# A change to a kernel

A Trainium2 kernel in Tile. Each change is traced through the code before it is run; then its result is given, and at the end why.

## The inputs

From the reference program:

~~~python
D_MODEL = 1024
BATCH = 1
SEQ = 4096
DEPTH = 1
CHUNK = 64
N_LEFT_CHUNKS = 8
BAND = (N_LEFT_CHUNKS + 1) * CHUNK
MIX_WIDTH = D_MODEL
ATTN_WIDTH = MIX_WIDTH // 2
HEAD_DIM = 64
N_HEADS = ATTN_WIDTH // HEAD_DIM
REL_CLIP = 256
POOL_WIDTH = MIX_WIDTH - ATTN_WIDTH
POOL_WINDOWS = (2, 4, 8, 16)
N_POOL_GROUPS = len(POOL_WINDOWS)
POOL_GROUP = POOL_WIDTH // N_POOL_GROUPS
IN_WIDTH = 3 * ATTN_WIDTH + POOL_WIDTH + MIX_WIDTH
EPS = 1e-6
NEG_INF = -1e30
kernel_name = "hybrid_chunk_attn_pool_block"
_drawn_inputs = setup_inputs
def setup_inputs(seed: int = 0) -> dict:
    key = jax.random.key(seed)
    ks = jax.random.split(key, 12)
    f32 = jnp.float32
    x = jax.random.normal(ks[0], (BATCH, SEQ, D_MODEL), f32)
    c = jax.random.normal(ks[1], (BATCH, D_MODEL), f32)
    norm_g = 1.0 + 0.02 * jax.random.normal(ks[2], (DEPTH, D_MODEL), f32)
    w_ada = 0.5 * D_MODEL ** -0.5 * jax.random.normal(ks[3], (DEPTH, D_MODEL, 3 * D_MODEL), f32)
    b_ada = 0.02 * jax.random.normal(ks[4], (DEPTH, 3 * D_MODEL), f32)
    w_in = D_MODEL ** -0.5 * jax.random.normal(ks[5], (DEPTH, D_MODEL, IN_WIDTH), f32)
    q_norm_g = 1.0 + 0.02 * jax.random.normal(ks[6], (DEPTH, HEAD_DIM), f32)
    k_norm_g = 1.0 + 0.02 * jax.random.normal(ks[7], (DEPTH, HEAD_DIM), f32)
    rel_bias = 0.5 * jax.random.normal(ks[8], (DEPTH, N_HEADS, 2 * REL_CLIP + 1), f32)
    w_pool = POOL_GROUP ** -0.5 * jax.random.normal(ks[9], (DEPTH, N_POOL_GROUPS, POOL_GROUP, POOL_GROUP), f32)
    pool_scale = 1.0 + 0.02 * jax.random.normal(ks[10], (DEPTH, POOL_WIDTH), f32)
    w_out = MIX_WIDTH ** -0.5 * jax.random.normal(ks[11], (DEPTH, MIX_WIDTH, D_MODEL), f32)
    return {"x": x, "c": c, "norm_g": norm_g, "w_ada": w_ada, "b_ada": b_ada,
            "w_in": w_in, "q_norm_g": q_norm_g, "k_norm_g": k_norm_g,
            "rel_bias": rel_bias, "w_pool": w_pool, "pool_scale": pool_scale,
            "w_out": w_out}
def setup_inputs(seed=0):
    import zlib
    import numpy as np
    out = dict(_drawn_inputs(seed))
    spreads = {}
    factors = {'norm_g': 7.117,
     'b_ada': 3.612,
     'q_norm_g': 8.0,
     'k_norm_g': 8.0,
     'rel_bias': 6.399,
     'pool_scale': 8.0}
    for name, (base, spread) in spreads.items():
        noise = np.random.default_rng([zlib.crc32(name.encode()), seed]).standard_normal(out[name].shape)
        drawn = base * np.exp(spread * noise) if base else spread * noise
        out[name] = __import__('jax').numpy.asarray(drawn.astype(out[name].dtype))
    for name, factor in factors.items():
        out[name] = (out[name] * factor).astype(out[name].dtype)
    return out
~~~

## The kernel

This version passes the check below.

~~~python
from contextlib import ExitStack
import numpy as np
import concourse.bass as bass
import concourse.tile as tile
from concourse import mybir
from concourse._compat import with_exitstack
from concourse.masks import make_identity
F32 = mybir.dt.float32
F32R = mybir.dt.float32r
BF16 = mybir.dt.bfloat16
I32 = mybir.dt.int32
AF = mybir.ActivationFunctionType
ALU = mybir.AluOpType
AX = mybir.AxisListType
PSUM = bass.MemoryType.PSUM
DRAM = bass.MemoryType.DRAM
P = 128
D = 1024
S = 4096
KT = D // P
SG = 512
NSG = S // SG
NB = SG // P
H = 8
HD = 64
HP = 4
WIN = 640
LOOK = 1
RLB = 2
EPS = 1e-6
NEG = 1e30
C_C, C_NG, C_BA, C_PS, C_GQ, C_GK, C_END = 0, 8, 16, 40, 44, 45, 46
def merge(*lists):
    items = []
    for n, l in enumerate(lists):
        for i, f in enumerate(l):
            items.append(((i + 0.5) / len(l), n, i, f))
    items.sort(key=lambda t: t[:3])
    for t in items:
        t[3]()
@with_exitstack
def block_kernel(ctx, tc, x, xT, par, crow, w_adaT, w_in, w_uT, bias, w_pool, w_out, rcnt, out):
    nc = tc.nc
    ctx.enter_context(nc.allow_non_contiguous_dma(reason="small columns"))
    const = ctx.enter_context(tc.tile_pool(name="const", bufs=1))
    dram = ctx.enter_context(tc.tile_pool(name="dram", bufs=1, space=DRAM))
    w1 = ctx.enter_context(tc.tile_pool(name="w1", bufs=12))
    sh = ctx.enter_context(tc.tile_pool(name="b_h", bufs=3))
    pp = ctx.enter_context(tc.tile_pool(name="pp", bufs=2, space=PSUM))
    hT_d = [dram.tile([NB, P, KT, P], F32, name=f"hT_d{i}") for i in range(NSG)]
    gz_d = [dram.tile([4, P, SG], F32, name=f"gz_d{i}") for i in range(NSG)]
    yT_d = [dram.tile([NB, P, KT, P], F32, name=f"yT_d{i}") for i in range(NSG)]
    rs_d = [dram.tile([1, SG], F32, name=f"rs_d{i}") for i in range(NSG)]
    rl_d = [dram.tile([1, SG], F32, name=f"rl_d{i}") for i in range(4)]
    gate_d = dram.tile([1, D], F32, name="gate_d")
    ident = const.tile([P, P], F32, name="ident")
    make_identity(nc, ident)
    pt = const.tile([P, C_END], F32, name="pt")
    nc.sync.dma_start(pt, par)
    wi = w_in.rearrange("(k p) n -> p k n", p=P)
    xTv = xT.rearrange("(k p) t -> p k t", p=P)
    wo = w_out.rearrange("(k p) n -> p k n", p=P)
    def rsqrt(pool, src, n, inv_n, tag, eng=None):
        v = pool.tile([P, n], F32, name=f"{tag}v", tag=f"{tag}v", bufs=2)
        y = pool.tile([P, n], F32, name=f"{tag}y", tag=f"{tag}y", bufs=2)
        w = pool.tile([P, n], F32, name=f"{tag}w", tag=f"{tag}w", bufs=2)
        nc.vector.tensor_scalar(v, src, inv_n, EPS, op0=ALU.mult, op1=ALU.add)
        nc.vector.tensor_scalar(w.bitcast(I32), v.bitcast(I32), 1, None, op0=ALU.logical_shift_right)
        nc.vector.tensor_scalar(y.bitcast(I32), w.bitcast(I32), -1, 0x5F3759DF, op0=ALU.mult, op1=ALU.add)
        for _ in range(3):
            if eng is not None:
                eng.tensor_tensor(w, y, y, op=ALU.mult)
                eng.tensor_tensor(w, w, v, op=ALU.mult)
                eng.tensor_scalar(w, w, -0.5, 1.5, op0=ALU.mult, op1=ALU.add)
                eng.tensor_tensor(y, w, y, op=ALU.mult)
                continue
            nc.vector.scalar_tensor_tensor(w, y, -0.5, y, op0=ALU.mult, op1=ALU.mult)
            nc.vector.tensor_tensor(w, w, v, op=ALU.mult)
            nc.vector.scalar_tensor_tensor(y, w, 1.5, y, op0=ALU.add, op1=ALU.mult)
        return y
    def split(hi, lo, raw, eng):
        nc.scalar.copy(hi, raw)
        eng.tensor_tensor(lo, raw, hi.bitcast(F32), op=ALU.subtract)
    hq = {}
    NBLK = S // P
    def load_h(src, key, b, half, eng=None):
        sg, i = divmod(b, NB)
        raw = sh.tile([P, 4, P], F32, name="bhr", bufs=2)
        nc.sync.dma_start(raw, src[sg][i, :, half * 4 : half * 4 + 4, :])
        a_ = sh.tile([P, 4, P], F32R, name="bhh")
        l_ = sh.tile([P, 4, P], F32R, name="bhl")
        split(a_, l_, raw, eng or nc.gpsimd)
        for k in range(4):
            hq[key, half * 4 + k] = (a_[:, k, :], l_[:, k, :])
    WB = {}
    def load_wqkv(ph, part, stage, eng):
        q0 = ph * 256
        if part == 0:
            for j in range(KT // 2):
                a_ = w1.tile([P, 2, 512], F32R, name="w")
                b_ = w1.tile([P, 2, 512], F32R, name="w")
                for t in range(2):
                    s_ = stage()
                    r0 = (2 * j + t) * P
                    nc.sync.dma_start(
                        s_.rearrange("p (a n) -> p a n", a=2),
                        w_in[r0 : r0 + P, 0:1024].rearrange("p (a n) -> p a n", a=2)[:, :, q0 : q0 + 256],
                    )
                    split(a_[:, t, :], b_[:, t, :], s_, eng)
                    WB[ph, 0, 2 * j + t] = (a_[:, t, :], b_[:, t, :])
        else:
            for j in range(KT // 4):
                a_ = w1.tile([P, 4, 256], F32R, name="w")
                b_ = w1.tile([P, 4, 256], F32R, name="w")
                for t in range(2):
                    s_ = stage()
                    sv = s_.rearrange("p (a n) -> p a n", a=2)
                    k = 4 * j + 2 * t
                    nc.sync.dma_start(sv, wi[:, k : k + 2, 1024 + q0 : 1280 + q0])
                    split(a_[:, 2 * t : 2 * t + 2, :], b_[:, 2 * t : 2 * t + 2, :], sv, eng)
                    for q in range(2):
                        WB[ph, 1, k + q] = (a_[:, 2 * t + q, :], b_[:, 2 * t + q, :])
    with ExitStack() as ca:
        w2 = ca.enter_context(tc.tile_pool(name="a_w", bufs=12))
        wc = ca.enter_context(tc.tile_pool(name="a_c", bufs=1))
        xp = ca.enter_context(tc.tile_pool(name="a_x", bufs=4))
        hp = ca.enter_context(tc.tile_pool(name="a_h", bufs=9))
        st = ca.enter_context(tc.tile_pool(name="a_st", bufs=2))
        pp2 = ca.enter_context(tc.tile_pool(name="a_pp", bufs=4, space=PSUM))
        ptp = ca.enter_context(tc.tile_pool(name="a_pt", bufs=2, space=PSUM))
        xn, rbs = {}, {}
        def load_x(sg):
            ssq = st.tile([P, NB], F32, name="ssq")
            xs = []
            for b in range(NB):
                xt = xp.tile([P, D], F32, name="xt")
                t0 = sg * SG + b * P
                nc.sync.dma_start(xt, x[t0 : t0 + P, :])
                if sg == 0:
                    junk = xp.tile([P, D], BF16, name="rb", tag="rb", bufs=1)
                else:
                    junk = sh.tile([P, D], BF16, name="bhh", tag="bhh")
                nc.scalar.activation(junk, xt, AF.Square, accum_out=ssq[:, b : b + 1])
                xs.append(xt)
            r = rsqrt(st, ssq, NB, 1.0 / D, "rx")
            if sg == 0:
                for b in range(NB):
                    if b % 2:
                        nc.scalar.activation(xs[b], xs[b], AF.Copy, scale=r[:, b : b + 1])
                    else:
                        nc.vector.tensor_scalar(xs[b], xs[b], r[:, b : b + 1], None, op0=ALU.mult)
                xn[sg] = xs
                return
            nc.sync.dma_start(rs_d[sg].rearrange("o (b p) -> p (o b)", p=P), r)
            rb = xp.tile([P, SG], F32, name="rb", bufs=1)
            nc.sync.dma_start(rb, rs_d[sg].broadcast_to([P, SG]))
            rbs[sg] = rb
        mod = const.tile([P, 24], F32, name="mod")
        gcol = const.tile([P, KT], F32, name="gcol")
        psc = pt[:, C_PS : C_PS + 4]
        cb = wc.tile([P, D], F32, name="cb")
        def ada(pool, n):
            s_ = pool.tile([P, D], F32, name="xt" if pool is xp else "w_s")
            nc.sync.dma_start(s_, w_adaT[n * P : (n + 1) * P, :])
            acc = st.tile([P, 1], F32, name="acc", bufs=4)
            nc.vector.tensor_tensor_reduce(
                out=s_, in0=s_, in1=cb, scale=1.0, scalar=0.0, op0=ALU.mult, op1=ALU.add, accum_out=acc
            )
            nc.vector.tensor_tensor(mod[:, n : n + 1], acc, pt[:, C_BA + n : C_BA + n + 1], op=ALU.add)
        turn = [0]
        def a_stage():
            turn[0] += 1
            t = ("bhh", "bhl")[turn[0] % 2]
            return sh.tile([P, 512], F32, name=t, tag=t)
        G0 = [2560, 1536, 2048]
        WA = {}
        uv = w_uT.rearrange("(g i) k -> i g k", i=P)
        wph = wc.tile([P, 4, P], F32R, name="wph")
        wpl = wc.tile([P, 4, P], F32R, name="wpl")
        def load_wpool():
            s_ = a_stage().rearrange("p (g o) -> p g o", g=4)
            nc.sync.dma_start(s_, w_pool.rearrange("g i o -> i g o"))
            split(wph, wpl, s_, nc.gpsimd)
        WH = {}
        def fold_wu(k):
            j, t = divmod(k, 2)
            if t == 0:
                pool = w1 if j < 2 else w2
                WH[j] = (pool.tile([P, 2, 512], F32R, name="w"), pool.tile([P, 2, 512], F32R, name="w"))
            s_ = a_stage().rearrange("p (g k) -> p g k", g=4)
            nc.sync.dma_start(s_, uv[:, :, k * P : (k + 1) * P])
            a_ = wc.tile([P, 4, P], F32R, name="wuh", bufs=2)
            b_ = wc.tile([P, 4, P], F32R, name="wul", bufs=2)
            split(a_, b_, s_, nc.gpsimd)
            ps = ptp.tile([P, SG], F32, name="xtp")
            for g in range(4):
                o = ps[:, g * P : (g + 1) * P]
                nc.tensor.matmul(o, a_[:, g, :], wph[:, g, :], start=True, stop=False)
                nc.tensor.matmul(o, a_[:, g, :], wpl[:, g, :], start=False, stop=False)
                nc.tensor.matmul(o, b_[:, g, :], wph[:, g, :], start=False, stop=True)
            hi, lo = WH[j][0][:, t, :], WH[j][1][:, t, :]
            split(hi, lo, ps, nc.vector)
            WA[1, k] = (hi, lo)
        def load_wa(g, j):
            pool = w1 if (g == 0 or (g == 1 and j < 2)) else w2
            a_ = pool.tile([P, 2, 512], F32R, name="w")
            b_ = pool.tile([P, 2, 512], F32R, name="w")
            for t in range(2):
                s_ = a_stage()
                nc.sync.dma_start(s_, wi[:, 2 * j + t, G0[g] : G0[g] + 512])
                split(a_[:, t, :], b_[:, t, :], s_, nc.gpsimd if g == 0 else nc.vector)
                WA[g, 2 * j + t] = (a_[:, t, :], b_[:, t, :])
        order = [("zp", g) for g in range(4)] + [("u", g) for g in (3, 2, 1, 0)] + [("za", g) for g in range(4)]
        GI = {"zp": 0, "u": 1, "za": 2}
        hT = {}
        def prep(sg, j):
            xt = xp.tile([P, 2, SG], F32, name="xt")
            nc.sync.dma_start(xt, xTv[:, 2 * j : 2 * j + 2, sg * SG : (sg + 1) * SG])
            for t in range(2):
                k = 2 * j + t
                raw = xt[:, t, :]
                nc.gpsimd.tensor_tensor(raw, raw, rbs[sg], op=ALU.mult)
                nc.vector.tensor_scalar(
                    raw, raw, gcol[:, k : k + 1], mod[:, k : k + 1], op0=ALU.mult, op1=ALU.add
                )
                a_ = hp.tile([P, SG], F32R, name="hhi")
                l_ = hp.tile([P, SG], F32R, name="hlo")
                split(a_, l_, raw, nc.vector)
                nc.sync.dma_start(
                    hT_d[sg][:, :, k, :].rearrange("b p t -> p b t"), raw.rearrange("p (b t) -> p b t", b=NB)
                )
                hT[sg, k] = (a_, l_)
        def trans(sg, k):
            b_ = ptp.tile([P, SG], F32, name="xtp")
            for b in range(NB):
                nc.tensor.transpose(
                    out=b_[:, b * P : (b + 1) * P], in_=xn[sg][b][:, k * P : (k + 1) * P], identity=ident
                )
            raw = sh.tile([P, SG], F32, name="bhr", tag="bhr", bufs=2)
            nc.scalar.activation(
                raw, b_, AF.Identity, scale=gcol[:, k : k + 1], bias=mod[:, k : k + 1]
            )
            a_ = hp.tile([P, SG], F32R, name="hhi")
            l_ = hp.tile([P, SG], F32R, name="hlo")
            split(a_, l_, raw, nc.gpsimd)
            nc.sync.dma_start(
                hT_d[sg][:, :, k, :].rearrange("b p t -> p b t"), raw.rearrange("p (b t) -> p b t", b=NB)
            )
            hT[sg, k] = (a_, l_)
        gzs = {}
        def proj(sg, n, k, ps):
            kind, g = order[n]
            a_, l_ = hT[sg, k]
            wh, wl = WA[GI[kind], k]
            cs = slice(g * P, (g + 1) * P)
            nc.tensor.matmul(ps, wh[:, cs], a_, start=k == 0, stop=False)
            nc.tensor.matmul(ps, wh[:, cs], l_, start=False, stop=False)
            nc.tensor.matmul(ps, wl[:, cs], a_, start=False, stop=k == KT - 1)
        def evac(sg, n, ps):
            kind, g = order[n]
            if kind != "u":
                z_ = wk.tile([P, SG], F32, name="gz", bufs=5)
                nc.scalar.activation(z_, ps, AF.Sigmoid)
                nc.vector.tensor_tensor(z_, z_, ps, op=ALU.mult)
                if kind == "za":
                    nc.sync.dma_start(gz_d[sg][g], z_)
                else:
                    gzs[g] = z_
                return
            u = wk.tile([P, SG + 16], F32, name="u")
            nc.gpsimd.tensor_copy(u[:, 0:16], halo[g])
            nc.scalar.copy(u[:, 16:], ps)
            nc.gpsimd.tensor_copy(halo[g], u[:, SG : SG + 16])
            prev, w = u, 1
            E = SG + 16
            for _ in range(g + 1):
                nx = wk.tile([P, E], F32, name="win")
                lo = 2 * w - 1
                nc.vector.tensor_tensor(nx[:, lo:E], prev[:, lo:E], prev[:, lo - w : E - w], op=ALU.add)
                prev, w = nx, 2 * w
            if sg == 0:
                f = wk.tile([P, 16], F32, name="first")
                nc.vector.tensor_tensor(f, prev[:, 16:32], rc[:, g, :], op=ALU.mult)
            m = prev[:, 16:]
            nc.vector.scalar_tensor_tensor(m, prev[:, 16:], 1.0 / w, u[:, 16:], op0=ALU.mult, op1=ALU.subtract)
            if sg == 0:
                nc.vector.tensor_tensor(m[:, 0:16], f, u[:, 16:32], op=ALU.subtract)
            y = wk.tile([P, SG], F32, name="yp")
            nc.vector.scalar_tensor_tensor(y, m, psc[:, g : g + 1], gzs.pop(g), op0=ALU.mult, op1=ALU.mult)
            store_y(sg, 4 + g, y)
        def store_y(sg, k, y):
            nc.sync.dma_start(
                yT_d[sg][:, :, k, :].rearrange("b p t -> p b t"), y.rearrange("p (b t) -> p b t", b=NB)
            )
        nc.sync.dma_start(cb, crow.broadcast_to([P, D]))
        first = [pp.tile([P, SG], F32, name="ps") for _ in range(2)]
        first += [pp2.tile([P, SG], F32, name="aps") for _ in range(4)]
        with tc.tile_pool(name="a_ada", bufs=4) as ap_:
            ada(ap_, 0)
            ada(ap_, 8)
            with tc.high_priority():
                load_x(0)
            load_wpool()
            for k in range(KT):
                if k % 2 == 0:
                    load_wa(0, k // 2)
                if k > 0:
                    ada(ap_, k)
                    ada(ap_, 8 + k)
                nc.vector.scalar_tensor_tensor(
                    gcol[:, k : k + 1], mod[:, 8 + k : 9 + k], 1.0, pt[:, C_NG + k : C_NG + k + 1],
                    op0=ALU.add, op1=ALU.mult,
                )
                trans(0, k)
                for n in range(4):
                    proj(0, n, k, first[n])
                fold_wu(k)
                for n in range(4, 6):
                    proj(0, n, k, first[n])
        wk = ca.enter_context(tc.tile_pool(name="a_wk", bufs=2))
        rc = wc.tile([P, 4, 16], F32, name="rc")
        nc.sync.dma_start(rc, rcnt)
        halo = [wc.tile([P, 16], F32, name=f"halo{g}") for g in range(4)]
        for g in range(4):
            nc.gpsimd.memset(halo[g], 0.0)
        for sg in range(NSG):
            nxt = sg + 1 < NSG
            for n in range(12):
                if n == 4 and nxt:
                    load_x(sg + 1)
                if sg == 0 and n < 6:
                    ps = first[n]
                    if n >= 2:
                        load_wa(2, n - 2)
                else:
                    ps = pp.tile([P, SG], F32, name="ps") if n % 2 else pp2.tile([P, SG], F32, name="aps")
                    for k in range(KT):
                        proj(sg, n, k, ps)
                        if nxt and n == 11 and k % 2 == 0:
                            prep(sg + 1, k // 2)
                evac(sg, n, ps)
                if not nxt and n == 3:
                    load_wqkv(0, 0, lambda: a_stage(), nc.vector)
                if not nxt and n == 9:
                    for half in range(2):
                        load_h(hT_d, (0, 0), 0, half, nc.vector)
                if not nxt and n == 7:
                    load_wqkv(0, 1, lambda: a_stage(), nc.vector)
            if not nxt:
                for j in range(8):
                    ada(xp, 16 + j)
                nc.sync.dma_start(gate_d.rearrange("o (j p) -> p (o j)", p=P), mod[:, 16:24])
    op = ctx.enter_context(tc.tile_pool(name="b_qk", bufs=6))
    WO = {}
    gate = {}
    def load_wo(n, j, pool, stage):
        a_ = pool.tile([P, 2, 512], F32R, name="w")
        b_ = pool.tile([P, 2, 512], F32R, name="w")
        for t in range(2):
            s_ = stage()
            nc.sync.dma_start(s_, wo[:, 2 * j + t, n * 512 : n * 512 + 512])
            split(a_[:, t, :], b_[:, t, :], s_, nc.gpsimd)
            WO[n, 2 * j + t] = (a_[:, t, :], b_[:, t, :])
    def out_items(key, b, ns, after=None):
        items = []
        hold = {}
        def one(n, k):
            if k == 0:
                hold[n] = pp.tile([P, SG], F32, name="ps")
                if n == ns[0]:
                    xr = hold["x"] = {}
                    for m in ns:
                        xr[m] = op.tile([P, 512], F32, name="qkr")
                        nc.sync.dma_start(xr[m], x[b * P : (b + 1) * P, m * 512 : (m + 1) * 512])
            ps = hold[n]
            a_, l_ = hq[key, k]
            wh, wl = WO[n, k]
            nc.tensor.matmul(ps, a_, wh, start=k == 0, stop=False)
            nc.tensor.matmul(ps, a_, wl, start=False, stop=False)
            nc.tensor.matmul(ps, l_, wh, start=False, stop=k == KT - 1)
            if n == ns[-1] and k in (3, 7) and after is not None:
                load_h(yT_d, *after, k // 4)
            if k == KT - 1:
                ot = op.tile([P, 512], F32, name="qkr")
                nc.vector.tensor_tensor(ot, ps, gate[n], op=ALU.mult)
                xr = hold["x"][n]
                (nc.vector if key[0] != "o" else nc.gpsimd).tensor_tensor(ot, ot, xr, op=ALU.add)
                nc.sync.dma_start(out[b * P : (b + 1) * P, n * 512 : (n + 1) * 512], ot)
        for n in ns:
            for k in range(KT):
                items.append(lambda n=n, k=k: one(n, k))
        return items
    with ExitStack() as cb:
        bp = cb.enter_context(tc.tile_pool(name="b_bias", bufs=1))
        kp = cb.enter_context(tc.tile_pool(name="b_k", bufs=1))
        vp = cb.enter_context(tc.tile_pool(name="b_v", bufs=14))
        qp = cb.enter_context(tc.tile_pool(name="b_q", bufs=2))
        sp = cb.enter_context(tc.tile_pool(name="b_s", bufs=8))
        wk = cb.enter_context(tc.tile_pool(name="b_wk", bufs=2))
        st = cb.enter_context(tc.tile_pool(name="b_st", bufs=4))
        psp = cb.enter_context(tc.tile_pool(name="b_ps", bufs=1, space=PSUM))
        ptp = cb.enter_context(tc.tile_pool(name="b_pt", bufs=3, space=PSUM))
        pop = cb.enter_context(tc.tile_pool(name="b_po", bufs=1, space=PSUM))
        nb = {}
        def load_bias(ph, h):
            t_ = bp.tile([P, WIN], F32, name=f"nb{h}")
            nc.sync.dma_start(t_, bias[ph * HP + h])
            nc.gpsimd.tensor_scalar(t_, t_, -1.0, None, op0=ALU.mult)
            nc.gpsimd.memset(t_[0:64, 576:640], NEG)
            nc.gpsimd.memset(t_[64:128, 0:64], NEG)
            nb[ph, h] = t_
        gqn = bp.tile([P, 1], F32, name="gqn")
        nc.vector.tensor_scalar(gqn, pt[:, C_GQ : C_GQ + 1], -0.125, None, op0=ALU.mult)
        gk = pt[:, C_GK : C_GK + 1]
        ring = [kp.tile([P, 3 * SG], F32R, name=f"kr{h}") for h in range(HP)]
        def slot(ph, sg):
            return (ph * NSG + sg) % 3
        Vt, QK, QS, QL = {}, {}, {}, {}
        def proj_items(ph, b, after=None):
            items = []
            hold = {}
            def chunk(c, k):
                if k == 0:
                    hold[c] = pp.tile([P, SG], F32, name="ps")
                ps = hold[c][:, 0:512] if c == 0 else hold[c][:, 0:256]
                a_, l_ = hq[(ph, b), k]
                wh, wl = WB[ph, c, k]
                nc.tensor.matmul(ps, a_, wh, start=k == 0, stop=False)
                nc.tensor.matmul(ps, a_, wl, start=False, stop=False)
                nc.tensor.matmul(ps, l_, wh, start=False, stop=k == KT - 1)
                if k == KT - 1:
                    if c == 0:
                        evac_qk(ps)
                    else:
                        evac_v(ps)
                if c == 1 and k in (3, 7) and after is not None:
                    load_h(*after, k // 4, nc.vector if ph == 0 and b < 5 else None)
            def evac_qk(ps):
                raw = op.tile([P, 512], F32, name="qkr")
                nc.scalar.copy(raw, ps)
                sq = wk.tile([P, 512], F32, name="sq", bufs=1)
                nc.gpsimd.tensor_tensor(sq, raw, raw, op=ALU.mult)
                ssq = st.tile([P, 8], F32, name="ssq")
                nc.vector.tensor_reduce(ssq, sq.rearrange("p (a b) -> p a b", b=HD), axis=AX.X, op=ALU.add)
                r = rsqrt(st, ssq, 8, 1.0 / HD, "rq", nc.gpsimd)
                r3 = raw.rearrange("p (a b) -> p a b", b=HD)
                nc.gpsimd.tensor_tensor(r3, r3, r.unsqueeze(2).broadcast_to([P, 8, HD]), op=ALU.mult)
                QK[ph, b] = raw
            def evac_v(ps):
                v = vp.tile([P, 2, 2, P], F32R, name="v")
                pv = ps.rearrange("p (q e d) -> p q e d", q=2, e=2)
                for e in range(2):
                    hi = v[:, :, e, e * HD : (e + 1) * HD]
                    lo = v[:, :, e, (1 - e) * HD : (2 - e) * HD]
                    split(hi, lo, pv[:, :, e, :], nc.vector)
                Vt[ph, b] = v
            for c in range(2):
                for k in range(KT):
                    items.append(lambda c=c, k=k: chunk(c, k))
            return items
        def tq_items(ph, sg):
            def tq(which, pair):
                ps = ptp.tile([P, SG], F32, name="ptps")
                c0 = which * 256 + pair * P
                for i in range(NB):
                    nc.tensor.transpose(
                        out=ps[:, i * P : (i + 1) * P], in_=QK[ph, sg * NB + i][:, c0 : c0 + P], identity=ident
                    )
                if which == 0:
                    ql = qp.tile([P, SG], F32R, name=f"ql{pair}")
                    QL[ph, sg, pair] = ql
                for e in range(2):
                    s0 = slice(e * HD, e * HD + HD)
                    s1 = slice((1 - e) * HD, (1 - e) * HD + HD)
                    if which == 0:
                        qs = qp.tile([P, SG], F32R, name=f"qs{pair}{e}")
                        nc.scalar.activation(qs[s0], ps[s0], AF.Copy, scale=gqn[s0])
                        nc.scalar.activation(qs[s1], ps[s0], AF.Copy, scale=gqn[s0])
                        nc.vector.scalar_tensor_tensor(
                            ql[s0], ps[s0], gqn[s0], qs[s0].bitcast(F32), op0=ALU.mult, op1=ALU.subtract
                        )
                        QS[ph, sg, 2 * pair + e] = qs
                    else:
                        sl = slot(ph, sg) * SG
                        ks = ring[2 * pair + e][:, sl : sl + SG]
                        nc.scalar.activation(ks[s0], ps[s0], AF.Copy, scale=gk[s0])
                        nc.vector.scalar_tensor_tensor(
                            ks[s1], ps[s0], gk[s0], ks[s0].bitcast(F32), op0=ALU.mult, op1=ALU.subtract
                        )
            return [lambda w=w, p=p: tq(w, p) for p in range(2) for w in range(2)]
        Pt, Ot, Ls, rlb = {}, {}, {}, {}
        def s1_items(ph, sg, h):
            def one(i):
                pr, e = divmod(h, 2)
                rows = slice(e * HD, e * HD + HD)
                ps = psp.tile([P, 1024], F32, name="sps")
                qc = slice(i * P, (i + 1) * P)
                sl = slot(ph, sg)
                s0 = i * P
                if sg > 0 and sl > 0:
                    k0 = (sl - 1) * SG + i * P
                    s0 = SG - WIN // 2
                    parts = [(s0, k0, WIN // 2), (SG, k0 + WIN // 2, WIN // 2)]
                else:
                    parts = [(SG, sl * SG, (i + 1) * P)]
                    if sg > 0:
                        parts.insert(0, (i * P, slot(ph, sg - 1) * SG + i * P, SG - i * P))
                ks = ring[h]
                for pos, k0, n in parts:
                    o = ps[:, pos : pos + n]
                    nc.tensor.matmul(o, QS[ph, sg, h][:, qc], ks[:, k0 : k0 + n], start=True, stop=False)
                    nc.tensor.matmul(o, QL[ph, sg, pr][rows, qc], ks[rows, k0 : k0 + n], start=False, stop=True)
                w0 = 0 if sg > 0 else 512 - i * P
                p_ = sp.tile([P, WIN], F32, name="p")
                mx = st.tile([P, 1], F32, name="mx")
                nc.vector.tensor_tensor_reduce(
                    out=p_[:, w0:WIN],
                    in0=ps[:, s0 + w0 : s0 + WIN],
                    in1=nb[ph, h][:, w0:WIN],
                    scale=1.0,
                    scalar=3e38,
                    op0=ALU.add,
                    op1=ALU.min,
                    accum_out=mx,
                )
                if i == 0:
                    Ls[ph, sg, h] = st.tile([P, NB], F32, name="ls")
                ls = Ls[ph, sg, h][:, i : i + 1]
                nc.scalar.activation(p_[:, w0:WIN], p_[:, w0:WIN], AF.Exp, scale=-1.0, bias=mx, accum_out=ls)
                if i == NB - 1:
                    rl = st.tile([P, NB], F32, name="rl")
                    nc.vector.reciprocal(rl, Ls[ph, sg, h])
                    rd = rl_d[h]
                    nc.sync.dma_start(rd.rearrange("o (b p) -> p (o b)", p=P), rl)
                    if e == 0:
                        rlb[pr] = wk.tile([P, SG], F32, name="rlb", bufs=RLB)
                    nc.sync.dma_start(rlb[pr][rows], rd.broadcast_to([HD, SG]))
                    if e == 1:
                        g_ = rlb[pr]
                        gl = wk.tile([P, SG], F32, name="gzb", bufs=1)
                        nc.sync.dma_start(gl, gz_d[sg][ph * 2 + pr])
                        nc.gpsimd.tensor_tensor(g_, g_, gl, op=ALU.mult)
                Pt[ph, sg, h, i] = p_
            return [lambda i=i: one(i) for i in range(NB)]
        def s2_items(ph, sg, h):
            js = [0, 1, 2, 3] if sg == 0 else [-1, 0, -2, -3, 1, -4, 2, 3]
            pts = {}
            pr, e = divmod(h, 2)
            hold = {}
            def tr(j):
                ilo, ihi = max(j, 0), min(j + 4, 3)
                ps = ptp.tile([P, SG], F32, name="ptps")
                for i in range(ilo, ihi + 1):
                    w = (j - i + 4) * P
                    nc.tensor.transpose(
                        out=ps[:, i * P : (i + 1) * P], in_=Pt[ph, sg, h, i][:, w : w + P], identity=ident
                    )
                r = slice(ilo * P, (ihi + 1) * P)
                a_ = wk.tile([P, SG], F32R, name="pth", bufs=3)
                l_ = wk.tile([P, SG], F32R, name="ptl", bufs=3)
                nc.scalar.copy(a_[:, r], ps[:, r])
                nc.vector.tensor_tensor(l_[:, r], ps[:, r], a_[:, r].bitcast(F32), op=ALU.subtract)
                pts[j] = (a_, l_, r)
            def pv(n):
                j = js[n]
                if n == 0:
                    hold["o"] = pop.tile([P, SG], F32, name="ops")
                o = hold["o"]
                a_, l_, r = pts.pop(j)
                v = Vt[ph, sg * NB + j][:, pr, e, :]
                last = n == len(js) - 1
                nc.tensor.matmul(o[:, r], v, a_[:, r], start=n == 0, stop=False, skip_group_check=True)
                nc.tensor.matmul(o[:, r], v, l_[:, r], start=False, stop=last, skip_group_check=True)
                if last:
                    fin(o)
            def fin(o):
                if e == 0:
                    Ot[pr] = wk.tile([P, SG], F32, name="osum", bufs=1)
                s0 = slice(e * HD, e * HD + HD)
                s1 = slice((1 - e) * HD, (1 - e) * HD + HD)
                t_ = wk.tile([P, SG], F32, name="oshift", bufs=1)
                nc.scalar.copy(t_[s0], o[s1])
                nc.vector.tensor_tensor(Ot[pr][s0], o[s0], t_[s0], op=ALU.add)
                if e == 1:
                    g_ = rlb[pr]
                    nc.gpsimd.tensor_tensor(Ot[pr], Ot[pr], g_, op=ALU.mult)
                    store_y(sg, ph * 2 + pr, Ot[pr])
            n = len(js)
            seq = [lambda m=m: tr(js[m]) for m in range(LOOK)]
            for m in range(n):
                if m + LOOK < n:
                    seq.append(lambda m=m: tr(js[m + LOOK]))
                seq.append(lambda m=m: pv(m))
            return seq
        units = [(ph, sg, h) for ph in range(2) for sg in range(NSG) for h in range(HP)]
        stage = lambda: sh.tile([P, 512], F32, name="bhr", tag="bhr", bufs=2)
        seq = [(ph, b) for ph in range(2) for b in range(NBLK)]
        NOUT = 12
        outs = [("o", b) for b in range(NOUT)]
        chain = [(hT_d, kb, kb[1]) for kb in seq] + [(yT_d, ko, ko[1]) for ko in outs]
        after = {chain[i][1]: chain[i + 1] for i in range(len(chain) - 1)}
        after[outs[-1]] = (yT_d, ("r", NOUT), NOUT)
        plan = {u: [] for u in range(-1, 64)}
        for b in range(6):
            plan[-1].append((0, b))
        for u in range(26):
            plan[u].append((0, u + 6))
        for u, bs in ((27, (0,)), (28, (1, 2)), (29, (3,)), (30, (4,)), (31, (5,))):
            plan[u] += [(1, b) for b in bs]
        for u in range(32, 58):
            plan[u].append((1, u - 26))
        for n, ko in enumerate(outs):
            plan[58 + n // 2].append(ko)
        for h in range(HP):
            load_bias(0, h)
        def block_items(kb):
            if kb[0] == "o":
                return out_items(kb, kb[1], [0], after[kb][1:] if kb in after else None)
            nx = after.get(kb)
            if nx is not None and nx[1][0] == "o":
                nx = None
            if nx is not None:
                nx = (nx[0], nx[1], nx[2])
            it = proj_items(*kb, after=nx)
            if kb[1] >= 4 and kb[1] % 4 == 0:
                for n, f in enumerate(tq_items(kb[0], kb[1] // 4 - 1)):
                    it.insert((2 if kb != (0, 4) else 9) + (5 if kb != (0, 4) else 3) * n, f)
            return it
        for u in range(-1, 64):
            if u >= 28 and u < 32:
                load_bias(1, u - 28)
            work = [f for kb in plan[u] for f in block_items(kb)]
            none = lambda: None
            if u in (26, 58):
                work = [none] * 6 + [f for t in tq_items(u // 58, NSG - 1) for f in (t, none, none)] + work
            if u == 27:
                work = [none] * 20 + work
            if u == 58:
                load_h(yT_d, outs[0], 0, 0)
                load_h(yT_d, outs[0], 0, 1)
            if u < 0:
                for f in work:
                    f()
                merge(s1_items(*units[0]))
                continue
            s1 = s1_items(*units[u + 1]) if u + 1 < 64 else []
            merge(s2_items(*units[u]), s1, work)
            if u == 25:
                load_wqkv(1, 0, stage, nc.gpsimd)
                load_wqkv(1, 1, stage, nc.vector)
            if u == 57:
                for n in range(2):
                    gate[n] = ring[n][:, SG : 2 * SG].bitcast(F32)
                    nc.sync.dma_start(gate[n], gate_d[:, n * 512 : (n + 1) * 512].broadcast_to([P, 512]))
                for j in range(KT // 2):
                    load_wo(0, j, w1, stage)
                for j in range(2):
                    load_wo(1, j, w1, stage)
    with ExitStack() as cd:
        w3 = cd.enter_context(tc.tile_pool(name="d_w", bufs=4))
        gp = cd.enter_context(tc.tile_pool(name="d_g", bufs=1))
        stage = lambda: sh.tile([P, 512], F32, name="bhr", tag="bhr", bufs=2)
        for n in range(2):
            gate[n] = gp.tile([P, 512], F32, name=f"gate{n}")
            nc.sync.dma_start(gate[n], gate_d[:, n * 512 : (n + 1) * 512].broadcast_to([P, 512]))
        rest = [("r", b, [0]) for b in range(NOUT, NOUT + 4)]
        rest += [("r", b, [0, 1]) for b in range(NOUT + 4, NBLK)] + [("s", b, [1]) for b in range(NOUT + 4)]
        for i, (t, b, ns) in enumerate(rest):
            nx = None
            if i + 1 < len(rest):
                t2, b2, _ = rest[i + 1]
                nx = ((t2, b2), b2)
            for f in out_items((t, b), b, ns, nx):
                f()
            if i in (1, 2):
                load_wo(1, i + 1, w3, stage)
def kernel(**inputs):
    import concourse.bacc as _bacc
    from concourse.bass_utils import run_bass_kernel_spmd as _run
    a = {k: np.asarray(v) for k, v in inputs.items()}
    col = lambda v: np.ascontiguousarray(v.reshape(-1, P).T)
    par = np.concatenate(
        [
            col(a["c"][0]),
            col(a["norm_g"][0]),
            col(a["b_ada"][0]),
            col(a["pool_scale"][0]),
            np.tile(a["q_norm_g"][0], 2).reshape(P, 1),
            np.tile(a["k_norm_g"][0], 2).reshape(P, 1),
        ],
        axis=1,
    )
    rel = np.arange(WIN)[None, :] - 512 - np.arange(P)[:, None]
    idx = np.clip(rel, -256, 256) + 256
    bias = a["rel_bias"][0][:, idx]
    cnt = np.minimum(np.arange(1, 17)[None, :], np.array([2, 4, 8, 16])[:, None]).astype(np.float32)
    rcnt = np.broadcast_to((np.float32(1.0) / cnt)[None], (P, 4, 16))
    arrays = {
        "x": a["x"][0],
        "xT": a["x"][0].T,
        "par": par,
        "crow": a["c"],
        "w_adaT": a["w_ada"][0].T,
        "w_in": a["w_in"][0],
        "w_uT": a["w_in"][0][:, 1536:2048].T,
        "bias": bias,
        "w_pool": a["w_pool"][0],
        "w_out": a["w_out"][0],
        "rcnt": rcnt,
    }
    arrays = {f"in_{k}_dram": np.ascontiguousarray(v) for k, v in arrays.items()}
    nc = _bacc.Bacc("TRN2", target_bir_lowering=False, num_devices=1)
    args = [
        nc.dram_tensor(k, v.shape, mybir.dt.from_np(v.dtype), kind="ExternalInput").ap() for k, v in arrays.items()
    ]
    args.append(nc.dram_tensor("out_0_dram", (S, D), F32, kind="ExternalOutput").ap())
    with tile.TileContext(nc, schedule_with_timeline_sim=True) as tc:
        block_kernel(tc, *args)
    r = _run(nc, [arrays], core_ids=[0])
    return r.results[0]["out_0_dram"].reshape(1, S, D)
~~~

## The check

Each version is built for the chip and then run in the instruction-level simulator with its race detector on. The run must end, and the outputs must be finite and agree with the reference within bounds. A version can fail by a data race, a semaphore race, a deadlock, NaN or inf, wrong values, a read of memory that it has not written, or a refusal by the build. The simulator fills memory that was never written with NaN and refuses most reads of bytes that still belong to an earlier tile. Tile gives a tile its slot at its first write; tiles of one tag take their slots in the order in which the code first writes them, while other ready work may be reordered; a deadlock over slots is found when the kernel is built.

## Change 1, to the kernel above

~~~diff
--- before.py
+++ after.py
@@ -413,6 +413,11 @@
         nc.vector.tensor_scalar(gqn, pt[:, C_GQ : C_GQ + 1], -0.125, None, op0=ALU.mult)
         gk = pt[:, C_GK : C_GK + 1]
         ring = [kp.tile([P, 3 * SG], F32R, name=f"kr{h}") for h in range(HP)]
+        qlo = [[kp.tile([P, SG], F32R, name=f"ql{h}_{i}") for i in range(2)] for h in range(HP)]
+        for h in range(HP):
+            z = slice((1 - h % 2) * HD, (2 - h % 2) * HD)
+            for t_ in qlo[h]:
+                nc.gpsimd.memset(t_[z].bitcast(F32), 0.0)
         def slot(ph, sg):
             return (ph * NSG + sg) % 3
         Vt, QK, QS, QL = {}, {}, {}, {}
@@ -466,9 +471,6 @@
                     nc.tensor.transpose(
                         out=ps[:, i * P : (i + 1) * P], in_=QK[ph, sg * NB + i][:, c0 : c0 + P], identity=ident
                     )
-                if which == 0:
-                    ql = qp.tile([P, SG], F32R, name=f"ql{pair}")
-                    QL[ph, sg, pair] = ql
                 for e in range(2):
                     s0 = slice(e * HD, e * HD + HD)
                     s1 = slice((1 - e) * HD, (1 - e) * HD + HD)
@@ -476,9 +478,11 @@
                         qs = qp.tile([P, SG], F32R, name=f"qs{pair}{e}")
                         nc.scalar.activation(qs[s0], ps[s0], AF.Copy, scale=gqn[s0])
                         nc.scalar.activation(qs[s1], ps[s0], AF.Copy, scale=gqn[s0])
+                        ql = qlo[2 * pair + e][(ph * NSG + sg) % 2]
                         nc.vector.scalar_tensor_tensor(
                             ql[s0], ps[s0], gqn[s0], qs[s0].bitcast(F32), op0=ALU.mult, op1=ALU.subtract
                         )
+                        QL[ph, sg, 2 * pair + e] = ql
                         QS[ph, sg, 2 * pair + e] = qs
                     else:
                         sl = slot(ph, sg) * SG
@@ -509,7 +513,7 @@
                 for pos, k0, n in parts:
                     o = ps[:, pos : pos + n]
                     nc.tensor.matmul(o, QS[ph, sg, h][:, qc], ks[:, k0 : k0 + n], start=True, stop=False)
-                    nc.tensor.matmul(o, QL[ph, sg, pr][rows, qc], ks[rows, k0 : k0 + n], start=False, stop=True)
+                    nc.tensor.matmul(o, QL[ph, sg, h][:, qc], ks[:, k0 : k0 + n], start=False, stop=True)
                 w0 = 0 if sg > 0 else 512 - i * P
                 p_ = sp.tile([P, WIN], F32, name="p")
                 mx = st.tile([P, 1], F32, name="mx")
~~~

### Trace

1. The diff, in order.
- After `ring`, pool `b_k` (bufs=1) gains `qlo`: 4 heads by 2 tiles `[P, SG]` F32R, names `ql{h}_{i}`. Each tile has one 64-row half memset to 0 on GpSimd.
- In `tq`, the allocation of `ql{pair}` from `qp` goes, and its `QL[ph, sg, pair]` entry with it.
- In `tq`, `ql` becomes `qlo[2*pair+e][(ph*NSG+sg) % 2]`, and `QL` is keyed by head.
- In `s1_items`, the second matmul takes all 128 rows of `QL[..., h]` and `ks`, not `rows`.

2. Who writes each byte of `qlo`? For h=0 (e=0), z is rows 64..128 (zeros) and `ql[s0]` writes rows 0..64. For h=1, z is 0..64 and s0 is 64..128. Columns 0..512 are written in both halves, through the F32 bitcast for the memset and as F32R for the residual. All 128 rows are covered before a score matmul reads them. `ks` was already read over all rows by the first matmul, and its s0 and s1 halves are both written, so nothing unwritten is read.

3. Are the values the same? For h=0 the product over rows 0..64 is q_lo by k_hi. Rows 64..128 give 0 by k_lo, with k_lo finite. The sum equals the old one. For h=1 the halves swap. The matmul now has K=128, N up to 512 and the same PSUM region, so it is legal. `rows` is still used for `rlb`.

4. Does the parity reuse collide? Let g = ph*8+sg. Group g=0 writes `ql*_0`, g=1 `ql*_1`, g=2 `ql*_0`. The `tq` items of g=2 come with block (0,12), which is in `plan[6]`. In unit 6 the s1 items are for unit 7, sg=1, so the readers of g=0 ended with the s1 of unit 3, traced in unit 2. At the phase turn, g=7 is written in unit 26 (index 1) and read by units 28..31. Group g=8 is written with block (1,4) in unit 30 at index 0, whose last readers were g=6, up to unit 27. At the end, g=15 is written in unit 58 at index 1, whose previous readers were g=13, up to unit 55. Tile tracks the write-after-read on a persistent tile, and trace order has reader before writer, so values hold and no slot cycle arises.

5. Does the space hold? `ql0` and `ql1` with bufs=2 release 4 × 2048 = 8192 B per partition. `qlo` adds 8 × 2048 = 16384 B. Growth is 8192 B, so the attention section is summed in bytes, small tiles rounded up to 32 B.
- `const`: 512 + 192 + 96 + 32 = 832.
- `w1`: 12 × 4096 = 49152.
- `b_h`: 2 × 2048 + 3 × 2048 + 3 × 2048 = 16384.
- `b_qk`: 6 × 2048 = 12288.
- `b_bias`: 4 × 2560 + 32 = 10272.
- `b_k`: ring 4 × 6144 = 24576, plus 16384, giving 40960.
- `b_v`: 14 × 2048 = 28672.
- `b_q`: four `qs` tags × 2 × 2048 = 16384.
- `b_s`: 8 × 2560 = 20480.
- `b_wk`: sq 2048, rlb 4096, gzb 2048, pth 6144, ptl 6144, osum 2048, oshift 2048 = 24576.
- `b_st`: ssq 128, rq tags 192, mx 128, ls 128, rl 128 = 704.

The total is 220704 B. Before the change it was 212512 B.

6. What is the limit? The Trainium skill's SBUF page gives 224 KiB active less 16 KiB of DMA descriptor scratch, about 208 KiB = 212992 B. The old section left under 500 B. The new one exceeds the limit by over 7700 B. Could a pool be already closed? `a_w`, `a_c`, `a_x`, `a_h`, `a_st` and `a_wk` close with `ca` and are not in the sum. The rest are all open in the `cb` block, and `w1`, `b_h` and `b_qk` live in `ctx`. No rounding choice for small tiles recovers over 7700 B, since all the small tiles together are under 2 KiB.

7. Weighing. The arithmetic, coverage and parity reuse in steps 2 to 4 close. The pool total does not depend on the schedule: eight resident 2 KiB tiles replace four slots in a section that had under 500 B free. The forecast is that allocation fails while building, before any instruction runs. The remaining doubt is only whether the builder's limit is the 208 KiB figure.

Verdict before the run: the build refuses it (chance of passing: 5 in 100).

### Result

The version was refused by the build.

~~~text
ValueError: Not enough space for pool "b_wk" with 24 kb per partition, max_allocated=0 in MemoryType.SB. There was 17 kb per partition left
  Pool allocated at kernel.py:399
  line 722, in kernel: block_kernel(tc, *args)
~~~

## Trying a fix

Steps 5 and 6 found this fault. The message's 24 kb is step 5's `b_wk` figure, 24576 B. Its 17 kb left is about 212,800 B less the 195424 B of the pools opened before `b_wk`, about 17,400 B; `b_st` needs a further 704 B.

~~~diff
--- before.py
+++ after.py
@@ -414,5 +414,5 @@
         gk = pt[:, C_GK : C_GK + 1]
         ring = [kp.tile([P, 3 * SG], F32R, name=f"kr{h}") for h in range(HP)]
-        qlo = [[kp.tile([P, SG], F32R, name=f"ql{h}_{i}") for i in range(2)] for h in range(HP)]
+        qlo = [[kp.tile([P, SG], F32R, name=f"ql{h}_{i}") for i in range(1 + h // 2)] for h in range(HP)]
         for h in range(HP):
             z = slice((1 - h % 2) * HD, (2 - h % 2) * HD)
@@ -476,8 +476,8 @@
                     s1 = slice((1 - e) * HD, (1 - e) * HD + HD)
                     if which == 0:
-                        qs = qp.tile([P, SG], F32R, name=f"qs{pair}{e}")
+                        qs = qp.tile([P, SG], F32R, name=f"qs{pair}{e}", bufs=1 + pair)
                         nc.scalar.activation(qs[s0], ps[s0], AF.Copy, scale=gqn[s0])
                         nc.scalar.activation(qs[s1], ps[s0], AF.Copy, scale=gqn[s0])
-                        ql = qlo[2 * pair + e][(ph * NSG + sg) % 2]
+                        ql = qlo[2 * pair + e][(ph * NSG + sg) % (1 + pair)]
                         nc.vector.scalar_tensor_tensor(
                             ql[s0], ps[s0], gqn[s0], qs[s0].bitcast(F32), op0=ALU.mult, op1=ALU.subtract
~~~

Two `qlo` tiles and two `qs` slots go, 8192 B: 220704 becomes 212512 B, the total that fitted before. Group g is written in unit 4g-2, while heads 0 and 1 of group g-1 are last read in units 4g-5 and 4g-4, so one copy is ordered. Head 3 is read in 4g-2, so pair 1 keeps two. The remaining risk is a fault hidden behind the refusal, such as the F32 memset feeding an F32R matmul. Chance of passing: 82 in 100.

The patched version passed the check.

The run confirms that 212512 B fits and that the zeroed halves and full-row matmuls check out; the patched version was not run on a chip. The patch cures the fault and gives up the second copy of `qlo` and `qs` for heads 0 and 1, an overlap between groups. Head 2, last read in unit 4g-3, could also keep one. "Group g is written in unit 4g-2" fails for g=0, which is written in unit -1.

## Why change 1 failed

The deciding rule is that a pool must fit in what the pools still open leave per partition, whatever the schedule does later. It comes from the message; the limit of about 208 KiB comes from the Trainium skill's SBUF page. Before the change, four `ql{pair}` slots in `b_q` served the two heads of each pair, and that sharing kept the section under the limit, by under 500 B.

On a chip. The build refuses this version, so no program exists and nothing reaches a chip.

The trace in hindsight. The forecast was right. Steps 5 and 6 decided it: growth of 8192 B against under 500 B free. The result settles the doubt left in step 7, whether the builder's limit is the 208 KiB figure: the message fits it. The coverage, value and parity findings of steps 2 to 4 were not run in this version, since the build ended first. The patched version ran with the zeroed halves and the full-row matmul, and with parity reuse only for heads 2 and 3; for heads 0 and 1 it relies on one copy, so the full parity scheme was never run.

To carry over. When a change adds tiles, copies or bytes to an SBUF pool, as here by giving each head its own resident tiles, sum every pool open at that point in bytes against the usable SBUF per partition; a section with under 500 B spare cannot take even one more 2 KiB tile.
